# A change to a kernel

A Trainium2 kernel in raw Bass. Each change is traced through the code before it is run; then its result is given, and at the end why.

## The inputs

From the reference program:

~~~python
D_MODEL = 1024
BATCH = 1
SEQ = 512
DEPTH = 2
N_MIXERS = 2
N_MLSTM_LAYERS = (DEPTH + N_MIXERS - 1) // N_MIXERS
N_ATTN_LAYERS = DEPTH // N_MIXERS
MLSTM_HEADS = 4
MLSTM_QK_DIM = D_MODEL // (2 * MLSTM_HEADS)
MLSTM_V_DIM = D_MODEL // MLSTM_HEADS
MLSTM_CHUNK = 128
MLSTM_N_GATES = 4 * MLSTM_HEADS
MLSTM_IN_WIDTH = 2 * MLSTM_HEADS * MLSTM_QK_DIM + 2 * D_MODEL + MLSTM_N_GATES
FGATE_BIAS_LO = 3.0
FGATE_BIAS_HI = 6.0
ATTN_HEAD_DIM = 64
ATTN_Q_HEADS = D_MODEL // ATTN_HEAD_DIM
ATTN_KV_HEADS = 4
ATTN_GROUP = ATTN_Q_HEADS // ATTN_KV_HEADS
WINDOW = 128
ATTN_BLOCK = 128
ATTN_IN_WIDTH = (ATTN_Q_HEADS + 2 * ATTN_KV_HEADS) * ATTN_HEAD_DIM
ROPE_THETA = 10000.0
D_FF = -(-(8 * D_MODEL) // (3 * 256)) * 256
EPS = 1e-6
N_HEADS_A = 8
HEAD_DIM_A = 64
KV_LATENT = 256
IDX_HEADS = 8
IDX_DIM = 64
TOPK_MAX = 256
Q_BLOCK = 128
SSM_D_INNER = 1024
SSM_HEADS = 16
SSM_HEAD_DIM = SSM_D_INNER // SSM_HEADS
SSM_GROUPS = 2
SSM_STATE = 128
SSM_CONV = 4
SSM_CHUNK = 128
def setup_inputs(seed=0):
    out = dict(first_inputs(seed))
    for name, value in second_inputs(seed + 1).items():
        if name != "x":
            out[name + "_2"] = value
    return out
def setup_inputs(seed=0):
    import zlib
    import numpy as np
    out = dict(_drawn_inputs(seed))
    spreads = {}
    factors = {'attn_sink': 8.0,
     'l0_kv_norm_2': 8.0,
     'l0_ssm_norm_2': 2.859,
     'l0_ffn_norm_2': 3.407,
     'l1_conv_norm_2': 2.698,
     'l1_ffn_norm_2': 6.102,
     'final_norm_2': 2.826}
    for name, (base, spread) in spreads.items():
        noise = np.random.default_rng([zlib.crc32(name.encode()), seed]).standard_normal(out[name].shape)
        drawn = base * np.exp(spread * noise) if base else spread * noise
        out[name] = __import__('jax').numpy.asarray(drawn.astype(out[name].dtype))
    for name, factor in factors.items():
        out[name] = (out[name] * factor).astype(out[name].dtype)
    return out
~~~

## The kernel

This version passes the check below. Parts that the changes do not touch are left out, as marked.

~~~python
from contextlib import ExitStack
import numpy as np
import concourse.bass as bass
from concourse import mybir
F32 = mybir.dt.float32
F32R = mybir.dt.float32r
BF16 = mybir.dt.bfloat16
I32 = mybir.dt.int32
ALU = mybir.AluOpType
ACT = mybir.ActivationFunctionType
AX_X = mybir.AxisListType.X
ds = bass.ds
P = 128
S = 512
# ... lines 15 to 22 left out
MH, MDK, MDV = 4, 128, 256
AH, AKV, AHD, WINDOW = 16, 4, 64, 128
# ... lines 25 to 27 left out
def build(nc, A, out, stop_after=99):
    def rows(w, kt0, nk, c0, n):
        return w[kt0 * P:(kt0 + nk) * P, c0:c0 + n].rearrange("(k p) n -> p k n", p=P)
    panels, groups = [], []
    first_panel, first_group = {}, {}
# ... lines 33 to 57 left out
    panel(w, 0, engine="dve", parts=[(0, g0, MH), (32, g0 + 2 * MH, MH), (P, g0 + MH, MH), (P + 32, g0 + 3 * MH, MH)])
# ... lines 59 to 75 left out
    for j in range(4):
        parts = []
        for t in (2 * j, 2 * j + 1):
            for half in range(2):
                head = 8 * (t // 4) + 4 * half + t % 4
# ... lines 81 to 87 left out
    panel(w, 0, engine="dve", parts=[(0, o_ik, HDA), (HDA, o_ik, HDA), (P, o_iw, NHA), (P + 32, o_dt, SH)])
# ... lines 89 to 121 left out
    group_panel, n = [], 0
# ... lines 123 to 139 left out
    drained_at = [None] * len(groups)
    emptied = {"act": 0, "dve": 0, "gate": 0}
    for g, (_, e) in enumerate(groups):
        if e in emptied:
            emptied[e] += 1
            drained_at[g] = (e, emptied[e])
    for name, norm in OUT_NORM.items():
        for c in range(D // PW):
            drained_at[first_group[name] + c] = ("stream", 4 * norm + c + 1)
    for j in range(6):
        drained_at[first_group["s_xbc"] + j] = ("conv", 2 * j + 2)
    for name in FFN:
        for j in range(NPAIR):
            drained_at[first_group[name + "_up"] + 2 * j + 1] = ("unit", unit_of[name] + j + 1)
    ctx = ExitStack()
    with ctx:
        def sem(name):
            return ctx.enter_context(nc.semaphore(name))
# ... lines 158 to 161 left out
        def put(name, shape, dt=F32):
            size = int(np.prod(shape[1:])) * (2 if dt == BF16 else 4)
            t = nc.alloc_sbuf_tensor_at(name, shape, dt, offset=cursor[0])
            cursor[0] = (cursor[0] + size + 63) // 64 * 64
            assert cursor[0] <= top, (name, cursor[0] - top)
            return t
# ... lines 168 to 174 left out
        sq = put("sq", [P, 2, S])
        tmp = put("tmp", [P, 2, S])
        rstd = put("rstd", [P, S])
        ident = put("ident", [P, P])
        ones = put("ones", [P, P])
        cols = put("cols", [P, 98])
        cols2 = put("cols2", [P, 84])
# ... lines 182 to 189 left out
        wrow = put("wrow", [98, P])
        wrow2 = put("wrow2", [84, P])
# ... lines 192 to 207 left out
        w_q = put("w_q", [P, AH, S], F32R)
        w_khi = put("w_khi", [P, AKV, S], F32R)
        w_klo = put("w_klo", [P, AKV, S], F32R)
        w_v = put("w_v", [P, NT, AKV * AHD])
        w_o = put("w_o", [P, NT, AH * AHD])
        w_mask = put("w_mask", [P, 3 * P])
        w_sink = put("w_sink", [P, AH])
# ... lines 215 to 222 stand in the diff
        w_ang = put("w_ang", [P, S])
        w_int = put("w_int", [P, S], I32)
        w_perm = put("w_perm", [P, P])
# ... lines 226 to 280 left out
        bank = ctx.enter_context(nc.psum_tensor("bank", [P, 8, 512], F32))
        SUM = 7
        SCORE_BANKS = (0, 1, 6, 7)
        w_landed = [sem(f"w_landed{i}") for i in range(2)]
        hi_split = sem("hi_split")
        lo_split = sem("lo_split")
        w_used = sem("w_used")
# ... lines 288 to 293 stand in the diff
        t_ready = sem("t_ready")
        t_hi = sem("t_hi")
        t_lo = sem("t_lo")
        drained = {"act": sem("drained_act"), "dve": sem("drained_dve"), "stream": x_upd, "unit": t_ready,
# ... lines 298 to 301 left out
        dve_chain = sem("dve_chain")
# ... lines 303 to 305 left out
        par_in = sem("par_in")
# ... lines 307 to 309 left out
        cols_done = sem("cols_done")
# ... lines 311 to 341 left out
        w_rot = sem("w_rot")
        w_rope = sem("w_rope")
# ... lines 344 to 370 left out
        drained["conv"] = s_sems["conv"]
        OFF = [0, 512, 896, 1152]
# ... lines 373 to 375 left out
        def spaced(n):
            return n - sum(1 for a in AT_ONCE if a < n)
        def q_head(r, t, half):
            tile = 2 * (r - 1) + t
            return 8 * (tile // 4) + 4 * half + tile % 4
        chained = {"dve": 0, "act": 0, "pool": 0}
        chain_sem = {"dve": dve_chain, "act": act_chain, "pool": pool_chain}
        def link(eng, who, ins):
            chained[who] += 1
            ins.then_inc(chain_sem[who], 1)
            eng.wait_ge(chain_sem[who], chained[who])
        NPAR = 16 * 16
# ... lines 388 to 427 left out
        def _(pe):
            def xn(k):
                return xn_hi[:, k, :], xn_lo[:, k, :]
            def wait_pair(g):
                if g >= 2:
                    e, c = drained_at[g - 2]
                    pe.wait_ge(drained[e], c)
# ... lines 435 to 457 left out
            def project(name, count, unit=None, by_token=False):
                for i in range(count):
                    g = first_group[name] + i
                    wait_pair(g)
                    if by_token:
                        products_by_token(group_panel[g], g)
                    else:
                        products(group_panel[g], KD, 0, xn, g, unit=unit if i == 0 else None)
            def norm_sum(n):
# ... lines 467 to 479 stand in the diff
            def out_proj(name, norm, rhs, unit, kts=((0, KD),)):
                for c in range(D // PW):
                    g = first_group[name] + c
                    wait_pair(g)
                    for i, (kt0, nk) in enumerate(kts):
                        products(group_panel[g] + i, nk, kt0, rhs, g, i == 0, i == len(kts) - 1,
                                 unit=unit if c == 0 else None)
            def ffn(name):
# ... lines 488 to 492 left out
                def half(j, i, first=False):
                    if i == 0:
                        if dg or not first:
                            pe.wait_ge(drained["gate"], j + dg)
# ... lines 497 to 661 left out
            def turn_out(o, unit, count, out_sem, value):
                pe.wait_ge(out_sem, value)
                for k in range(count):
                    if k >= 2:
                        pe.wait_ge(t_lo, unit + k - 1)
                    for t in range(NT):
                        mm = pe.transpose(bank[:, k % 2, t * P:(t + 1) * P], o[:, t, k * P:(k + 1) * P], ident[:])
                    mm.then_inc(t_ready, 1)
                pe.wait_ge(t_lo, unit + count)
# ... lines 671 to 680 stand in the diff
                pe.wait_ge(w_factor, 1)
                for t in range(NT):
# ... lines 683 to 688 stand in the diff
                    wait_pair(g)
                    products(group_panel[g], KD, 0, xn, g)
                    if j >= 1:
                        rotate(j)
                rotate(4)
                g = first_group["a_out"]
# ... lines 695 to 700 stand in the diff
            def renorm():
                norm_sum(5)
            def sparse_and_scan():
# ... lines 704 to 707 left out
                for t in range(NT):
                    mm = pe.transpose(bank[:, 6, t * 48:(t + 1) * 48], s_row[:, 0, t * P:(t + 1) * P], ident[0:48, 0:48])
                mm.then_inc(q["iwt"], 1)
                pe.wait_ge(q["rows"], 5)
                pe.wait_ge(q["iwc"], 1)
                for t in range(NT):
                    pe.transpose(bank[:, 6, (2 * t) * 48:(2 * t + 1) * 48], s_row[:, 1, t * P:(t + 1) * P], ident[0:48, 0:48])
                    mm = pe.transpose(bank[:, 6, (2 * t + 1) * 48:(2 * t + 2) * 48], s_run[:, OFF[t]:OFF[t] + P],
                                      ident[0:48, 0:48])
# ... lines 717 to 727 left out
                pe.wait_ge(q["sq"], 1)
# ... lines 729 to 735 left out
                for i in range(8):
# ... lines 737 to 742 left out
                    mm.then_inc(q["kv"], 1)
# ... lines 744 to 780 left out
                def head(h):
# ... lines 782 to 794 left out
                for h in range(SH):
                    if h + 1 < SH:
                        spread(h + 1)
                    head(h)
# ... lines 799 to 804 left out
            def short_conv():
                for j in range(12):
                    g = first_group["c_in"] + j
                    wait_pair(g)
                    products(group_panel[g], KD, 0, xn, g, unit=unit_of["n7"] if j == 0 else None)
                    if j == 0:
# ... lines 811 to 819 stand in the diff
                    pe.wait_ge(x_upd, (k - 4) // 2 + 1)
# ... lines 821 to 826 stand in the diff
            if "f0" in todo:
                ffn("f0")
            if "a" in todo:
# ... lines 830 to 850 left out
        def _(act):
            def split_hi(n):
# ... lines 853 to 856 left out
                act.activation(w_hi[n % 2][:, 0:nk, :], w_raw[n % 2][:, 0:nk, :], ACT.Copy).then_inc(hi_split, 1)
# ... lines 858 to 860 left out
            def wait_group(g):
                act.wait_ge(w_used, group_panel[g] + groups[g][0])
            def pair(g):
                return bank[:, 2 * (g % 2):2 * (g % 2) + 2, :]
            def unit_hi(u, dst):
                act.wait_ge(t_ready, u + 1)
                act.activation(dst, tmp[:, u % 2, :], ACT.Copy).then_inc(t_hi, 1)
            def squares(r):
# ... lines 869 to 875 stand in the diff
                    act.wait_ge(sum_closed, r // 4)
                c = 2 * (r % 4)
                act.activation(sq[:], xT[:, c:c + 2, :], ACT.Square).then_inc(sq_done, 1)
            def root(n):
                act.wait_ge(sum_closed, n + 1)
                act.activation(rstd[:], bank[:, SUM, :], ACT.Sqrt, bias=eps_col[:, 0:1], scale=1.0 / D)\
# ... lines 882 to 886 left out
            def weighted_units(n, last, beside=False):
                if not beside:
                    act.wait_ge(w_used, last + 1)
                for k in range(KD):
                    unit_hi(unit_of[f"n{n}"] + k, xn_hi[:, k, :])
                    if k == 5:
                        squares(4 * n + 3)
                next_hi(last)
            def ffn(name):
# ... lines 896 to 898 left out
                def pairs(j, first=False):
                    act.wait_ge(w_landed[n % 2], j * 16 + (landed_at[n] + 16))
                    act.wait_ge(w_used, j * 2 + (n + 1))
                    act.activation(w_hi[n % 2][:], w_raw[n % 2][:], ACT.Copy).then_inc(hi_split, 1)
                    if first:
                        root(nrm)
                    act.wait_ge(drained["gate"], j + (dg + 1))
                    act.activation(sq[:], sq[:], ACT.Silu).then_inc(silu_done, 1)
                    act.wait_ge(t_ready, j + (u + 1))
                    act.activation(a_hi[:, ds(j * 2, 2), :], tmp[:], ACT.Copy).then_inc(t_hi, 1)
                    act.wait_ge(w_landed[(n + 1) % 2], j * 16 + (landed_at[n + 1] + 16))
                    act.wait_ge(w_used, j * 2 + (n + 2))
                    act.activation(w_hi[(n + 1) % 2][:], w_raw[(n + 1) % 2][:], ACT.Copy).then_inc(hi_split, 1)
# ... lines 912 to 924 left out
            def mlstm():
                norm(0)
                for j in range(2):
                    g = first_group["m_q"] + j
                    wait_group(g)
                    act.activation(m_qT[:, 2 * j:2 * j + 2, :], pair(g), ACT.Copy, scale=float(MDK) ** -0.5)\
                       .then_inc(drained["act"], 1)
# ... lines 932 to 945 left out
                for j in range(2):
                    g = first_group["m_k"] + j
                    wait_group(g)
                    act.activation(m_kT[:, 2 * j:2 * j + 2, :], pair(g), ACT.Copy).then_inc(drained["act"], 1)
# ... lines 950 to 952 left out
                for j in range(4):
                    g = first_group["m_o"] + j
                    wait_group(g)
                    act.activation(m_oT[:, 2 * j:2 * j + 2, :], pair(g), ACT.Sigmoid).then_inc(drained["act"], 1)
# ... lines 957 to 997 left out
            def attention(quads, m, q):
# ... lines 999 to 1010 left out
                def copy(e):
# ... lines 1012 to 1016 left out
                    act.activation(m["pt"][e % 2][:, 0:nb, :], bank[:, 2 + e % 2, 0:u["n"]].rearrange("p (j t) -> p j t", t=P),
                                   ACT.Copy).then_inc(q["pt_act"], 1)
# ... lines 1019 to 1028 left out
            def turn_out(unit, count, hi):
                for k in range(count):
                    act.wait_ge(t_ready, unit + k + 1)
                    act.activation(hi[:, k, :], bank[:, k % 2, :], ACT.Copy).then_inc(t_hi, 1)
            def window_attention():
                act.wait_ge(w_used, first_panel["a_k"])
                act.dma_start(w_int[:], A["positions"][0].partition_broadcast(P)).then_inc(w_par, 16)
                act.dma_start(w_freq[:], A["inv_freq"]).then_inc(w_par, 16)
# ... lines 1037 to 1057 stand in the diff
                    if r >= 1:
                        turned_hi(r - 1)
                    next_hi(group_panel[g])
                raw_pair(first_group["a_k"], 0)
                root(2)
                act.wait_ge(w_arg, 1)
                act.activation(w_cos[:], w_cos[:], ACT.Sin).then_inc(w_trig, 1)
                act.wait_ge(w_arg, 2)
                act.activation(w_sin[:], w_sin[:], ACT.Sin).then_inc(w_trig, 1)
                next_hi(first_panel["a_v"])
# ... lines 1068 to 1072 left out
                for c in range(3):
                    squares(12 + c)
# ... lines 1075 to 1080 left out
            def sparse_and_scan():
# ... lines 1082 to 1100 left out
                def queries(name, dst, done):
                    for j in range(2):
                        g = first_group[name] + j
                        wait_group(g)
                        act.activation(dst[:, 2 * j:2 * j + 2, :], pair(g), ACT.Copy).then_inc(drained["act"], 1)
                        act.wait_ge(drained["act"], drained_at[g][1])
# ... lines 1107 to 1117 left out
                act.activation(sq[:], pair(g), ACT.Square).then_inc(q["sq"], 1)
                act.activation(s_ckv[:], pair(g), ACT.Copy).then_inc(drained["act"], 1)
                next_hi(group_panel[g])
                act.wait_ge(q["sum"], 1)
                act.activation(rstd[:], bank[:, 6, :], ACT.Sqrt, bias=eps_col[:, 0:1], scale=1.0 / LAT).then_inc(q["std"], 1)
                queries("s_q", s_qT, "q")
                for i in range(8):
                    act.wait_ge(q["kv"], i + 1)
                    dst = s_kT[:, i, :] if i < 4 else s_v[:, i - 4, :]
                    act.activation(dst, bank[:, 4 + i % 2, :], ACT.Copy).then_inc(q["kvd"], 1)
                act.wait_ge(q["score"], len(INDEX))
                for j in range(6):
# ... lines 1130 to 1133 left out
                    for t in range(2):
                        k = 2 * j + t
                        act.activation(s_acc[:, t, :], pair(g)[:, t, :], ACT.Identity, scale=cols2[:, 36 + k:37 + k],
                                       bias=cols2[:, 48 + k:49 + k]).then_inc(q["tap"], 1)
# ... lines 1138 to 1142 left out
                for j in range(4):
                    g = first_group["s_z"] + j
                    wait_group(g)
                    act.activation(s_z[:, 2 * j:2 * j + 2, :], pair(g), ACT.Silu).then_inc(drained["act"], 1)
# ... lines 1147 to 1154 left out
                def decays(h):
                    if h >= 2:
                        act.wait_ge(q["y"], h - 1)
                    for i, parts in enumerate((((0, 0),), ((1, 0), (3, 384)), ((2, 0),))):
                        x = 3 * h + i
                        act.wait_ge(q["bc"], x + 1)
                        for j, o in parts:
                            n = S - j * P
                            last = act.activation(s_dec[h % 2][:, OFF[j]:OFF[j] + n], bank[:, x % 4, o:o + n], ACT.Exp,
                                                  bias=s_col[:, j, 1, 32 + h:33 + h])
                        last.then_inc(q["dec"], 1)
                def square_y(t):
# ... lines 1167 to 1169 left out
                    act.activation(sq[:, t % 2, :], s_xbc[:, t, :], ACT.Square).then_inc(q["ysq"], 1)
# ... lines 1171 to 1189 left out
            def short_conv():
                for j in range(4):
# ... lines 1192 to 1195 left out
                    act.activation(c_gate[:], pair(g), ACT.Copy).then_inc(drained["act"], 1)
# ... lines 1197 to 1203 left out
                for c in range(3):
                    squares(32 + c)
# ... lines 1206 to 1209 left out
            for src in (A["norm_mix_w"][0], A["norm_ffn_w"][0], A["norm_mix_w"][1], A["norm_ffn_w"][1],
                        A["norm_final_w"], A["l0_attn_norm_2"], A["l0_ffn_norm_2"], A["l1_conv_norm_2"],
                        A["l1_ffn_norm_2"], A["final_norm_2"], A["mlstm_norm_w"][0], A["l0_ssm_norm_2"]):
                act.dma_start(wrow[r:r + KD, :], src.rearrange("(k p) -> k p", p=P)).then_inc(par_in, 16)
                r += KD
            act.dma_start(wrow[r:r + 2, :], A["l0_kv_norm_2"].rearrange("(k p) -> k p", p=P)).then_inc(par_in, 16)
            act.dma_start(wrow2[0:48, :], A["l0_conv_w_2"].rearrange("t (k p) -> (t k) p", p=P)).then_inc(par_in, 16)
            act.dma_start(wrow2[48:60, :], A["l0_conv_b_2"].rearrange("(k p) -> k p", p=P)).then_inc(par_in, 16)
            act.dma_start(wrow2[60:84, :], A["l1_conv_w_2"].rearrange("t (k p) -> (t k) p", p=P)).then_inc(par_in, 16)
            for d in range(2):
                for which in range(2):
# ... lines 1221 to 1231 stand in the diff
            if "a" in todo:
                window_attention()
            if "f1" in todo:
# ... lines 1235 to 1247 left out
        def _(dve):
            def split_lo(n):
                dve.wait_ge(hi_split, n + 1)
                nk = panels[n][0]
                dve.tensor_tensor(w_lo[n % 2][:, 0:nk, :], w_raw[n % 2][:, 0:nk, :],
                                  w_hi[n % 2][:, 0:nk, :].bitcast(F32), ALU.subtract).then_inc(lo_split, 1)
            def next_lo(n):
                if n + 2 < NPAN:
                    split_lo(n + 2)
            def wait_group(g):
                dve.wait_ge(w_used, group_panel[g] + groups[g][0])
            def pair(g):
                return bank[:, 2 * (g % 2):2 * (g % 2) + 2, :]
            def unit_lo(u, hi, lo):
                dve.wait_ge(t_hi, u + 1)
                dve.tensor_tensor(lo, tmp[:, u % 2, :], hi.bitcast(F32), ALU.subtract).then_inc(t_lo, 1)
            def add_stream(g, c):
# ... lines 1265 to 1270 stand in the diff
                u = unit_of[f"n{n}"]
                for k in range(KD + 1):
                    if k < KD:
                        if u + k >= 2:
                            dve.wait_ge(t_lo, u + k - 1)
                        dve.scalar_tensor_tensor(out=tmp[:, (u + k) % 2, :], in0=xT[:, k, :],
                                                 scalar=cols[:, 8 * n + k:8 * n + k + 1], in1=rstd[:],
# ... lines 1278 to 1280 left out
            def weighted_units(n, g, last, beside=False):
                u = unit_of[f"n{n}"]
                def unit(k):
                    dve.wait_ge(t_lo, u + k - 1)
                    dve.tensor_scalar(tmp[:, (u + k) % 2, :], xT[:, k, :], cols[:, 8 * n + k:8 * n + k + 1], None,
# ... lines 1286 to 1296 left out
            def ffn(name):
# ... lines 1298 to 1301 left out
                def pairs(j, first=False):
# ... lines 1303 to 1309 left out
                    dve.tensor_tensor(sq[:], pair(g), factor, ALU.mult).then_inc(drained["gate"], 1)
# ... lines 1311 to 1313 left out
                    dve.tensor_tensor(tmp[:], sq[:], pair(g + 1), ALU.mult).then_inc(up_read, 1)
                    dve.wait_ge(up_read, j + (ds_ + 1))
                    dve.tensor_tensor(tmp[:], tmp[:], factor, ALU.mult).then_inc(t_ready, 1)
# ... lines 1317 to 1334 left out
            def mlstm():
# ... lines 1336 to 1338 left out
                for d in range(2):
                    r = 32 * d
                    last = dve.tensor_tensor(small[:, 40 + MH * d:40 + MH * (d + 1)], ident[:, r:r + MH],
                                             ident[:, 64 + r:64 + r + MH], ALU.add)
                    link(dve, "dve", last)
                for i in range(2 * MH):
                    dve.tensor_scalar(m_sel[:, i, :], ones[0:100, :], small[0:100, 40 + i:41 + i], -1.0,
# ... lines 1346 to 1354 left out
                for d in range(2):
                    last = dve.tensor_scalar(m_row[rr[d], 1, :], bank[rr[d], b + 1, :], m_bg[rr[d], 1:2], 0.0,
                                             ALU.add, ALU.min)
                    dve.tensor_scalar(m_row[rr[d], 2, :], bank[rr[d], b, :], m_bg[rr[d], 0:1], None, ALU.add)
                link(dve, "dve", dve.engine_nop())
                dve.engine_nop().then_inc(drained["dve"], 1)
# ... lines 1361 to 1366 stand in the diff
                for d in range(2):
                    link(dve, "dve", dve.tensor_tensor(m_row[rr[d], 2, :], m_row[rr[d], 2, :], m_row[rr[d], 1, :], ALU.subtract))
                for d in range(2):
                    link(dve, "dve", dve.tensor_tensor_scan(way(m_row[rr[d], 3, :], d), way(m_row[rr[d], 2, :], d),
                                                            way(m_row[rr[d], 2, :], d), 0.0, ALU.max, ALU.max))
                for d in range(2):
                    dve.tensor_tensor(m_row[rr[d], 1, :], m_row[rr[d], 1, :], m_row[rr[d], 3, :], ALU.add).then_inc(m_gates, 1)
                for d in range(2):
                    link(dve, "dve", dve.tensor_copy(m_max[rr[d], :], m_row[rr[d], 3, :]))
# ... lines 1376 to 1382 stand in the diff
                    g = first_group["m_v"] + j
                    wait_group(g)
                    dve.tensor_copy(m_v[:, :, j, 0:MDV], pair(g).rearrange("p b (t n) -> p (b t) n", t=2))\
                       .then_inc(drained["dve"], 1)
                    next_lo(group_panel[g])
                for j in range(4):
                    next_lo(first_panel["m_o"] + j)
# ... lines 1390 to 1406 left out
                def numerator(h, i):
# ... lines 1408 to 1422 left out
                    dve.scalar_tensor_tensor(out=hs, in0=bank[:, b + 1, 0:MDV], scalar=rec[:, 1:2], in1=hs,
                                             op0=ALU.mult, op1=ALU.add).then_inc(m_hsum, 1)
                    dve.engine_nop().then_inc(m_rel, 1)
                def mean_square(h):
                    o = 4 + 4 * (h % 2)
                    dve.wait_ge(m_ss, NT * (h + 1))
                    dve.tensor_scalar(small[:, 24 + 4 * (h % 2):28 + 4 * (h % 2)], small[:, o:o + 4], 1.0 / MDV, EPS,
                                      ALU.mult, ALU.add).then_inc(m_ms, 1)
                def scale(h):
                    dve.wait_ge(m_rs, h + 1)
                    for t in range(NT):
                        last = dve.tensor_scalar(m_hs[:, h % 2, t, :], m_hs[:, h % 2, t, :],
                                                 small[:, 32 + 4 * (h % 2) + t:33 + 4 * (h % 2) + t], None, ALU.mult)
                    last.then_inc(m_hn, 1)
# ... lines 1437 to 1529 left out
            def window_attention():
# ... lines 1531 to 1535 left out
                for b in range(4):
                    dve.memset(w_sign[b * 32:(b + 1) * 32, :], 1.0 if b % 2 else -1.0)
                    last = dve.tensor_copy(w_perm[:, b * 32:(b + 1) * 32], ident[:, (b ^ 1) * 32:((b ^ 1) + 1) * 32])
                last.then_inc(w_ready, 1)
# ... lines 1540 to 1543 left out
                for turn, shift, dst in ((0.25, np.pi / 2, w_cos), (0.0, 0.0, w_sin)):
# ... lines 1545 to 1550 left out
                    dve.tensor_scalar(dst[:], w_t2[:], -PI, None, ALU.max).then_inc(w_arg, 1)
                    if dst is w_cos:
                        dve.wait_ge(w_arg, 1)
                        next_lo(first_panel["a_k"])
                dve.wait_ge(w_arg, 2)
                dve.wait_ge(std_done, 3)
                dve.reciprocal(rstd[:], rstd[:]).then_inc(w_factor, 1)
                dve.wait_ge(w_factor, 1)
                g = first_group["a_v"]
# ... lines 1560 to 1562 left out
                dve.tensor_tensor(w_v[:], pair(g).rearrange("p b (t n) -> p (b t) n", t=2),
                                  w_rcol[:].unsqueeze(2).to_broadcast([P, NT, PW]), ALU.mult).then_inc(drained["dve"], 1)
                next_lo(first_panel["a_v"])
                dve.wait_ge(w_trig, 2)
                link(dve, "dve", dve.tensor_tensor(w_cos[:], w_cos[:], rstd[:], ALU.mult))
                link(dve, "dve", dve.scalar_tensor_tensor(out=w_sin[:], in0=w_sin[:], scalar=w_sign[:, 0:1], in1=rstd[:],
# ... lines 1569 to 1601 stand in the diff
                for c in range(3):
                    add_stream(first_group["a_out"] + c, c)
                    next_lo(first_panel["a_out"] + c)
                weighted_units(3, first_group["a_out"] + 3, first_panel["a_out"] + 3)
            def renorm():
                dve.wait_ge(std_done, 5)
                link(dve, "dve", dve.reciprocal(rstd[:], rstd[:]))
                for c in range(4):
                    for k in (2 * c, 2 * c + 1):
# ... lines 1611 to 1616 stand in the diff
                norm(5)
                g = first_group["s_misc"]
                dve.wait_ge(q["zero"], 1)
# ... lines 1620 to 1622 left out
                dve.tensor_copy(s_row[32:48, 0, :], bank[32:48, 2 * (g % 2) + 1, :]).then_inc(drained["dve"], 1)
                dve.wait_ge(drained["dve"], drained_at[g][1])
                dve.engine_nop().then_inc(q["row"], 1)
                next_lo(group_panel[g])
                next_lo(first_panel["s_iq"])
# ... lines 1628 to 1631 left out
                link(dve, "dve", dve.tensor_scalar(s_row[r, 2, :], s_row[r, 0, :], s_par[r, 0:1], 0.0, ALU.add, ALU.max))
                dve.tensor_tensor(s_row[r, 1, :], s_row[r, 1, :], s_row[r, 2, :], ALU.add).then_inc(q["rows"], 1)
                dve.wait_ge(q["rows"], 1)
                link(dve, "dve", dve.tensor_scalar(s_row[r, 2, :], s_row[r, 1, :], s_par[r, 2:3], -1.0, ALU.mult, ALU.mult))
                for j in range(NT):
                    n = S - j * P
                    dve.tensor_tensor_scan(s_run[r, OFF[j]:OFF[j] + n], ones[r, 0:1].to_broadcast([16, n]), s_row[r, 2, j * P:S],
                                           0.0, ALU.mult, ALU.add).then_inc(q["rows"], 1)
# ... lines 1640 to 1649 left out
                for i, (c, h) in enumerate(INDEX):
# ... lines 1651 to 1655 left out
                    else:
                        dve.scalar_tensor_tensor(out=x, in0=s_relu[:, i % 2, 0:n], scalar=s_iw[:, c, h:h + 1], in1=x,
                                                 op0=ALU.mult, op1=ALU.add).then_inc(q["score"], 1)
# ... lines 1659 to 1681 left out
                dve.wait_ge(drained["act"], drained_at[first_group["s_ckv"]][1])
                for t in range(2):
                    dve.scalar_tensor_tensor(out=s_ckv[:, t, :], in0=s_ckv[:, t, :], scalar=cols[:, 96 + t:97 + t],
                                             in1=rstd[:], op0=ALU.mult, op1=ALU.mult).then_inc(q["norm"], 1)
# ... lines 1686 to 1689 left out
                for j in range(6):
                    g = first_group["s_xbc"] + j
                    for tap in (2, 1, 0):
                        sh = 3 - tap
                        for t in range(2):
# ... lines 1695 to 1697 left out
                            last = dve.scalar_tensor_tensor(out=s_acc[:, t, sh:S], in0=pair(g)[:, t, 0:S - sh],
# ... lines 1699 to 1702 left out
                            else:
                                last.then_inc(q["conv"], 1)
# ... lines 1705 to 1708 left out
                dve.tensor_copy(s_identb[:], ident[:]).then_inc(q["sel"], 1)
# ... lines 1710 to 1714 left out
                dve.wait_ge(q["rows"], 5)
# ... lines 1716 to 1738 left out
                def gate(t):
                    dve.wait_ge(q["y"], 2 * t + 2)
                    dve.scalar_tensor_tensor(out=s_xbc[:, t, :], in0=s_xbc[:, t, :], scalar=s_par[:, 8 + t:9 + t],
                                             in1=bank[:, 4 + t % 2, :], op0=ALU.mult, op1=ALU.add).then_inc(q["yd"], 1)
# ... lines 1743 to 1768 left out
            def short_conv():
                for j in range(4):
# ... lines 1771 to 1777 left out
                    dve.wait_ge(drained["act"], drained_at[g][1])
                    dve.tensor_tensor(c_u[:], c_gate[:], pair(g + 1), ALU.mult).then_inc(drained["dve"], 1)
                    dve.wait_ge(drained["dve"], drained_at[g + 1][1])
# ... lines 1781 to 1784 left out
                    for tap in (2, 1, 0):
                        sh = 2 - tap
                        for t in range(2):
                            k = 2 * j + t
                            wcol = cols2[:, 60 + 8 * tap + k:61 + 8 * tap + k]
                            if tap == 2:
                                last = dve.tensor_scalar(c_acc[:, t, :], c_u[:, t, :], wcol, None, ALU.mult)
                            else:
                                last = dve.scalar_tensor_tensor(out=c_acc[:, t, sh:S], in0=c_u[:, t, 0:S - sh], scalar=wcol,
# ... lines 1794 to 1798 left out
                    for t in range(2):
                        last = dve.tensor_tensor(tmp[:, (u + t) % 2, :], c_acc[:, t, :], pair(g + 2)[:, t, :], ALU.mult)
                    last.then_inc(drained["dve"], 1)
                    dve.wait_ge(drained["dve"], drained_at[g + 2][1])
                    for t in range(2):
                        b = (u + t) % 2
                        dve.tensor_tensor(tmp[:, b, :], tmp[:, b, :], rstd[:], ALU.mult).then_inc(t_ready, 1)
                    for t in range(2):
                        unit_lo(u + t, c_hi[:, 2 * j + t, :], c_lo[:, 2 * j + t, :])
                    next_lo(group_panel[g] + 2)
                for c in range(3):
                    add_stream(first_group["c_out"] + c, c)
                    next_lo(first_panel["c_out"] + c)
                weighted_units(8, first_group["c_out"] + 3, first_panel["c_out"] + 3, beside=True)
# ... lines 1813 to 1827 stand in the diff
                ffn("f0")
            if "a" in todo:
                window_attention()
# ... lines 1831 to 1843 left out
            link(dve, "dve", dve.reciprocal(rstd[:], rstd[:]))
# ... lines 1845 to 1856 left out
        def _(pool):
            pool.memset(ones[:], 1.0).then_inc(consts, 1)
# ... lines 1859 to 1884 left out
            def add_squares(n):
                for c in range(3):
                    pool.wait_ge(sq_done, 4 * n + c + 1)
                    if c == 0:
                        pool.tensor_tensor(rstd[:], sq[:, 0, :], sq[:, 1, :], ALU.add).then_inc(sq_added, 1)
                    else:
                        pool.wait_ge(sq_added, 3 * spaced(n) + c)
                        link(pool, "pool", pool.tensor_tensor(rstd[:], rstd[:], sq[:, 0, :], ALU.add))
                        pool.tensor_tensor(rstd[:], rstd[:], sq[:, 1, :], ALU.add).then_inc(sq_added, 1)
# ... lines 1894 to 1897 left out
            if "a" in todo:
                pool.wait_ge(sum_closed, 3)
# ... lines 1900 to 1909 left out
            if "s" in todo:
                q = s_sems
                pool.wait_ge(sum_closed, 6)
# ... lines 1913 to 1940 left out
def layout(inputs):
# ... lines 1942 to 1944 left out
    half = AHD // 2
# ... lines 1946 to 1960 left out
~~~

## The check

Each version is built for the chip and then run in the instruction-level simulator with its race detector on. The run must end, and the outputs must be finite and agree with the reference within bounds. A version can fail by a data race, a semaphore race, a deadlock, NaN or inf, wrong values, a read of memory that it has not written, or a refusal by the build. The simulator fills memory that was never written with NaN and refuses most reads of bytes that still belong to an earlier tile. The race detector takes semaphore waits and drains, with what follows from them, as order. Queue order serves between TensorE's matmuls and transposes, except in the row-tile case below; on another engine it does not order a compute instruction's write after an earlier compute instruction's read, whatever the distance. It also counts as data races, when nothing orders them, two engines on one PSUM bank and 32-partition quadrant, reads included; two matmuls from different row tiles of one tiling mode into one bank and quadrant; and two Pool instructions in which different Q7 cores both read or both write the same 16 partitions, the cores being counted from each operand's start partition. A wait on an engine's compute instruction covers its earlier compute instructions. Most reads of SBUF or PSUM bytes last written under another tensor's name are refused, padding included.

## Change 1, to the kernel above

~~~diff
--- before.py
+++ after.py
@@ -215,8 +215,8 @@
         w_rcol = put("w_rcol", [P, NT])
         w_st = put("w_st", [P, 96])
         w_tail = cursor[0]
-        w_raw2 = put("w_raw2", [P, 2, S])
-        w_t1 = put("w_t1", [P, 2, S])
+        w_raw2 = put("w_raw2", [P, 4, S])
+        w_t1 = put("w_t1", [P, 4, S])
         w_t2 = put("w_t2", [P, S])
         w_cos = put("w_cos", [P, S])
         w_sin = put("w_sin", [P, S])
@@ -288,6 +288,7 @@
         x_upd = sem("x_upd")
         sq_done = sem("sq_done")
         sq_added = sem("sq_added")
+        sq_paired = sem("sq_paired")
         sq_summed = sem("sq_summed")
         sum_closed = sem("sum_closed")
         std_done = sem("std_done")
@@ -467,13 +468,13 @@
                 if n >= 1:
                     pe.wait_ge(std_done, n)
                 if n in AT_ONCE:
-                    for c in range(3):
-                        pe.wait_ge(sq_done, 4 * n + c + 1)
-                        pe.matmul(bank[:, SUM, :], ones[:], sq[:, 0, :], start=c == 0, stop=False)
-                        pe.matmul(bank[:, SUM, :], ones[:], sq[:, 1, :], start=False, stop=False).then_inc(sq_summed, 1)
-                else:
-                    pe.wait_ge(sq_added, 3 * spaced(n) + 3)
-                    pe.matmul(bank[:, SUM, :], ones[:], rstd[:], start=True, stop=False)
+                    for c in range(4):
+                        pe.wait_ge(sq_paired, 4 * (n - spaced(n)) + c + 1)
+                        pe.matmul(bank[:, SUM, :], ones[:], tmp[:, c % 2, :], start=c == 0, stop=c == 3)\
+                          .then_inc(sq_summed if c < 3 else sum_closed, 1)
+                    return
+                pe.wait_ge(sq_added, 3 * spaced(n) + 3)
+                pe.matmul(bank[:, SUM, :], ones[:], rstd[:], start=True, stop=False)
                 pe.wait_ge(sq_done, 4 * n + 4)
                 pe.matmul(bank[:, SUM, :], ones[:], sq[:, 0, :], start=False, stop=False)
                 pe.matmul(bank[:, SUM, :], ones[:], sq[:, 1, :], start=False, stop=True).then_inc(sum_closed, 1)
@@ -671,10 +672,11 @@
             def window_attention():
                 def rotate(r):
                     for t in range(2):
+                        slot = 2 * (r % 2) + t
                         pe.wait_ge(w_rawd, 2 * r + t + 1)
-                        if r >= 1:
-                            pe.wait_ge(w_rope, 2 * (r - 1) + t + 1)
-                        pe.matmul(bank[:, 4 + t, :], w_perm[:], w_raw2[:, t, :], start=True, stop=True).then_inc(w_rot, 1)
+                        if r >= 2:
+                            pe.wait_ge(w_rope, 2 * (r - 2) + t + 1)
+                        pe.matmul(bank[:, 4 + slot, :], w_perm[:], w_raw2[:, slot, :], start=True, stop=True).then_inc(w_rot, 1)
                 project("a_k", 1, unit=unit_of["n2"])
                 norm_sum(2)
                 project("a_v", 1, by_token=True)
@@ -683,6 +685,8 @@
                     mm = pe.transpose(bank[:, 6, t * P:(t + 1) * P], rstd[:, t * P:(t + 1) * P], ident[:])
                 mm.then_inc(w_fturned, 1)
                 pe.wait_ge(w_ready, 1)
+                g = first_group["a_v"]
+                pe.wait_ge(drained["dve"], drained_at[g][1])
                 rotate(0)
                 for j in range(4):
                     g = first_group["a_q"] + j
@@ -695,6 +699,7 @@
                 wait_pair(g)
                 wait_pair(g + 1)
                 pe.wait_ge(w_qklo, 6)
+                pe.wait_ge(w_rope, 8)
                 attention(w_quads, w_names, w_sem, before=lambda Q: Q == 8 and pe.wait_ge(w_qklo, 10))
                 turn_out(w_o, unit_of["a_h"], KD, w_sem["out"], len(w_quads))
                 out_proj("a_out", 3, xn, unit_of["a_h"])
@@ -811,9 +816,6 @@
                         norm_sum(7)
                 out_proj("c_out", 8, lambda k: (c_hi[:, k, :], c_lo[:, k, :]), unit_of["c_h"])
             pe.wait_ge(consts, 5)
-            pe.wait_ge(par_in, NPAR)
-            pe.transpose(bank[:, 4, 0:98], wrow[:], ident[0:98, 0:98])
-            pe.transpose(bank[:, 5, 0:84], wrow2[:], ident[0:84, 0:84]).then_inc(started, 1)
             pe.wait_ge(x_in, 16)
             for k in range(KD):
                 if k >= 4:
@@ -821,6 +823,9 @@
                 for t in range(NT):
                     mm = pe.transpose(bank[:, k % 4, t * P:(t + 1) * P], x_tok[:, t, k * P:(k + 1) * P], ident[:])
                 mm.then_inc(xt_turned, 1)
+            pe.wait_ge(par_in, NPAR)
+            pe.transpose(bank[:, 4, 0:98], wrow[:], ident[0:98, 0:98])
+            pe.transpose(bank[:, 5, 0:84], wrow2[:], ident[0:84, 0:84]).then_inc(started, 1)
             norm_sum(0)
             pe.wait_ge(x_upd, 4)
             mlstm()
@@ -869,7 +874,7 @@
                 act.wait_ge(x_upd, r + 1)
                 n = r // 4
                 if r % 4 and n in AT_ONCE:
-                    act.wait_ge(sq_summed, 3 * (n - spaced(n)) + r % 4)
+                    act.wait_ge(sq_paired, 4 * (n - spaced(n)) + r % 4)
                 elif r % 4:
                     act.wait_ge(sq_added, 3 * spaced(n) + r % 4)
                 elif r:
@@ -1037,21 +1042,22 @@
                 act.dma_start(w_sink[:], A["attn_sink"][0].partition_broadcast(P)).then_inc(w_par, 16)
                 def turned_hi(r):
                     for t in range(2):
+                        slot = 2 * (r % 2) + t
                         act.wait_ge(w_rope, 2 * r + t + 1)
                         for half in range(2):
                             rows = slice(64 * half, 64 * half + 64)
                             if r == 0:
                                 for out_rows in (slice(0, 64), slice(64, 128)):
-                                    last = act.activation(w_khi[out_rows, 2 * t + half, :], w_t1[rows, t, :], ACT.Copy)
+                                    last = act.activation(w_khi[out_rows, 2 * t + half, :], w_t1[rows, slot, :], ACT.Copy)
                             else:
-                                last = act.activation(w_q[rows, q_head(r, t, half), :], w_t1[rows, t, :], ACT.Copy)
+                                last = act.activation(w_q[rows, q_head(r, t, half), :], w_t1[rows, slot, :], ACT.Copy)
                         last.then_inc(w_qkhi, 1)
                 def raw_pair(g, r):
                     wait_group(g)
-                    if r >= 1:
-                        act.wait_ge(w_rope, 2 * r)
+                    if r >= 2:
+                        act.wait_ge(w_rope, 2 * (r - 1))
                     for t in range(2):
-                        ins = act.activation(w_raw2[:, t, :], bank[:, 2 * (g % 2) + t, :], ACT.Copy)
+                        ins = act.activation(w_raw2[:, 2 * (r % 2) + t, :], bank[:, 2 * (g % 2) + t, :], ACT.Copy)
                         ins.then_inc(w_rawd, 1)
                     act.wait_ge(w_rawd, 2 * r + 2)
                     act.nop().then_inc(drained["act"], 1)
@@ -1221,11 +1227,11 @@
                     o = 2 * MH * d + MH * which
                     act.dma_start(m_bg[32 * d:32 * d + MH, which:which + 1],
                                   A["mlstm_b_gate"][0, o:o + MH].rearrange("(h a) -> h a", a=1)).then_inc(bg_in, 16)
+            for r in range(4):
+                squares(r)
             split_hi(0)
             split_hi(1)
             act.wait_ge(bg_in, 64)
-            for r in range(4):
-                squares(r)
             mlstm()
             if "f0" in todo:
                 ffn("f0")
@@ -1265,6 +1271,11 @@
                 wait_group(g)
                 dve.tensor_tensor(xT[:, 2 * c:2 * c + 2, :], pair(g), xT[:, 2 * c:2 * c + 2, :], ALU.add)\
                    .then_inc(x_upd, 1)
+            def pair_squares(n, c):
+                dve.wait_ge(sq_done, 4 * n + c + 1)
+                if c >= 2:
+                    dve.wait_ge(sq_summed, 3 * (n - spaced(n)) + c - 1)
+                dve.tensor_tensor(tmp[:, c % 2, :], sq[:, 0, :], sq[:, 1, :], ALU.add).then_inc(sq_paired, 1)
             def norm(n):
                 dve.wait_ge(std_done, n + 1)
                 link(dve, "dve", dve.reciprocal(rstd[:], rstd[:]))
@@ -1361,6 +1372,7 @@
                 dve.wait_ge(m_soft, 2)
                 for d in range(2):
                     link(dve, "dve", dve.tensor_tensor(m_row[rr[d], 0, :], m_row[rr[d], 1, :], m_row[rr[d], 0, :], ALU.subtract))
+                next_lo(group_panel[g])
                 for d in range(2):
                     link(dve, "dve", dve.tensor_tensor_scan(way(m_row[rr[d], 1, :], d), way(m_row[rr[d], 4, :], d),
                                                             way(m_row[rr[d], 0, :], d), 0.0, ALU.mult, ALU.add))
@@ -1376,7 +1388,6 @@
                 for d in range(2):
                     dve.tensor_tensor(m_max[64 + 32 * d:64 + 32 * d + MH, :], m_row[rr[d], 3, :],
                                       m_max[rr[d], :].bitcast(F32), ALU.subtract).then_inc(m_selr, 1)
-                next_lo(group_panel[g])
                 for j in range(2):
                     next_lo(first_panel["m_k"] + j)
                 for j in range(4):
@@ -1569,33 +1580,37 @@
                                                           op0=ALU.mult, op1=ALU.mult))
                 def rope(r):
                     for t in range(2):
+                        slot = 2 * (r % 2) + t
                         dve.wait_ge(w_rawd, 2 * r + t + 1)
-                        dve.tensor_tensor(w_t1[:, t, :], w_raw2[:, t, :], w_cos[:], ALU.mult)
+                        dve.tensor_tensor(w_t1[:, slot, :], w_raw2[:, slot, :], w_cos[:], ALU.mult)
                         dve.wait_ge(w_rot, 2 * r + t + 1)
-                        link(dve, "dve", dve.tensor_tensor(w_t2[:], bank[:, 4 + t, :], w_sin[:], ALU.mult))
-                        dve.tensor_tensor(w_t1[:, t, :], w_t1[:, t, :], w_t2[:], ALU.add).then_inc(w_rope, 1)
+                        link(dve, "dve", dve.tensor_tensor(w_t2[:], bank[:, 4 + slot, :], w_sin[:], ALU.mult))
+                        dve.tensor_tensor(w_t1[:, slot, :], w_t1[:, slot, :], w_t2[:], ALU.add).then_inc(w_rope, 1)
                         dve.wait_ge(w_rope, 2 * r + t + 1)
                 def turned_lo(r):
                     for t in range(2):
+                        slot = 2 * (r % 2) + t
                         dve.wait_ge(w_qkhi, 2 * r + t + 1)
                         for half in range(2):
                             rows, across = slice(64 * half, 64 * half + 64), slice(64 - 64 * half, 128 - 64 * half)
                             if r == 0:
                                 kv = 2 * t + half
                                 for out_rows in (rows, across):
-                                    last = dve.tensor_tensor(w_klo[out_rows, kv, :], w_t1[rows, t, :],
+                                    last = dve.tensor_tensor(w_klo[out_rows, kv, :], w_t1[rows, slot, :],
                                                              w_khi[rows, kv, :].bitcast(F32), ALU.subtract)
                             else:
                                 head = q_head(r, t, half)
-                                last = dve.tensor_tensor(w_q[across, head, :], w_t1[rows, t, :],
+                                last = dve.tensor_tensor(w_q[across, head, :], w_t1[rows, slot, :],
                                                          w_q[rows, head, :].bitcast(F32), ALU.subtract)
                         last.then_inc(w_qklo, 1)
                     dve.wait_ge(w_qklo, 2 * r + 2)
                 rope(0)
                 for j in range(4):
                     next_lo(first_panel["a_q"] + j)
-                    turned_lo(j)
+                    if j < 3:
+                        turned_lo(j)
                     rope(j + 1)
+                turned_lo(3)
                 turned_lo(4)
                 attention(w_quads, w_names, w_sem)
                 turn_out(unit_of["a_h"], KD, xn_hi, xn_lo)
@@ -1611,6 +1626,9 @@
                         last = dve.scalar_tensor_tensor(out=xT[:, k, :], in0=xT[:, k, :], scalar=cols[:, 32 + k:33 + k],
                                                         in1=rstd[:], op0=ALU.mult, op1=ALU.mult)
                     last.then_inc(x_upd, 1)
+                    if c:
+                        pair_squares(5, c - 1)
+                pair_squares(5, 3)
                 dve.wait_ge(x_upd, 24)
             def sparse_and_scan():
                 q = s_sems
@@ -1813,15 +1831,18 @@
             dve.memset(eps_col[:], EPS).then_inc(zeroed, 1)
             dve.memset(m_v[:, :, :, MDV:MDV + 1], 1.0).then_inc(zeroed, 1)
             dve.memset(half_col[:], -0.5).then_inc(zeroed, 1)
-            split_lo(0)
-            split_lo(1)
-            dve.wait_ge(started, 1)
-            dve.tensor_copy(cols[:], bank[:, 4, 0:98]).then_inc(cols_done, 1)
-            dve.tensor_copy(cols2[:], bank[:, 5, 0:84]).then_inc(cols_done, 1)
             for r in range(4):
                 dve.wait_ge(xt_turned, 2 * r + 2)
                 b = (2 * r) % 4
                 dve.tensor_copy(xT[:, 2 * r:2 * r + 2, :], bank[:, b:b + 2, :]).then_inc(x_upd, 1)
+                if r:
+                    pair_squares(0, r - 1)
+            pair_squares(0, 3)
+            dve.wait_ge(started, 1)
+            dve.tensor_copy(cols[:], bank[:, 4, 0:98]).then_inc(cols_done, 1)
+            dve.tensor_copy(cols2[:], bank[:, 5, 0:84]).then_inc(cols_done, 1)
+            split_lo(0)
+            split_lo(1)
             dve.wait_ge(cols_done, 2)
             mlstm()
             if "f0" in todo:
~~~

### Trace

1. The hunks in order.
 - `w_raw2` and `w_t1` grow to `[P, 4, S]`.
 - `sq_paired` is a new semaphore.
 - PE `norm_sum` for `AT_ONCE` norms now makes four matmuls from `tmp[:, c % 2, :]` into bank 7.
 - PE `rotate` uses slots 0 to 3 and banks 4 to 7. New waits are `drained["dve"]` before `rotate(0)` and `w_rope >= 8` before `attention`.
 - The `wrow` and `wrow2` transposes move behind the `x_tok` transposes.
 - ACT `squares` waits on `sq_paired`. `turned_hi` and `raw_pair` use slots. The startup squares precede `split_hi(0)`.
 - DVE gains `pair_squares` at startup and in `renorm`. `next_lo` moves in mlstm. `rope` and `turned_lo` use slots, `turned_lo(3)` follows `rope(4)`, and the startup order changes.

2. Space. Each grown buffer goes from 4096 to 8192 bytes per partition, 8192 bytes more in all. `put` asserts against `top`. The value of `top` and most allocations are left out, so no total can be formed. Visible attention buffers come to about 70 KiB before `w_tail`, and the tail is now about 26.5 KiB. Nothing printed shows an overflow.

3. Which norms are `AT_ONCE`? Its line is left out, but `pair_squares` is called for 0 and 5 only. With {0, 5}, `n - spaced(n)` is 0 for n=0 and 1 for n=5. The PE waits for `sq_paired` 1..4 and then 5..8, and DVE increments four per norm. `sq_summed` still rises three per norm and `sum_closed` once, so `squares(4)` and `squares(24)` keep their values 1 and 6.

4. `tmp` slots within a norm. Pair 2 overwrites slot 0 after `sq_summed >= 3i+1`, which matmul 0 gives. Pair 3 overwrites slot 1 after `3i+2`, which matmul 1 gives. The later overwrite by `norm(n)` waits `std_done`, which follows ACT `root`, which waits `sum_closed` from matmul 3. PE's reads are therefore finished.

5. `sq` reuse. `squares(r)` with r%4=1 waits `sq_paired >= 4i+1`, so pair 0 has read `sq`; the values for 2 and 3 match likewise. The next norm's square waits `sum_closed`, and that matmul waited for the fourth pair.

6. Startup run by hand.
 - DVE r=0: `xt_turned >= 2`, copy, `x_upd`=1. ACT `squares(0)` gives `sq_done`=1.
 - DVE r=1: copy, `x_upd`=2, pair 0. ACT can then run `squares(1)`.
 - PE k=4 needs `x_upd >= 1` and k=6 needs 2; both arrive without `sq_summed`.
 - DVE r=2: pair 1. DVE r=3: copy, then pair 2 needs `sq_done` 3 and `sq_summed` 1.
 - By then PE has issued all eight groups of transposes, waits `par_in`, and enters `norm_sum(0)`. The sixteen parameter DMAs (12+1+3) are issued on ACT before its squares, so 256 is reached.
 - Pair 3, `started` and the `cols` copies follow. No cycle appears.

7. Is the protection for banks 4 and 5 lost? Earlier, `x_upd` followed the `cols` copies, so PE's `x_upd >= 4` covered them. Now it does not. `split_lo(0)` stands behind both copies on DVE, and mlstm products need the low halves of panel 0; that wait lies in omitted product code, though the split has no other purpose. The normalised units come later still: `dve.wait_ge(cols_done, 2)` precedes DVE `mlstm()`. `eps_col` is still written before the `x_upd` increments that ACT awaits.

8. `renorm`. Is `tmp` free at pair 0 of n=5? `link(... reciprocal ...)` comes first and covers earlier DVE reads; ACT reads are ordered by DVE's `t_hi` waits. DVE c=1 raises `x_upd` to 22 and waits `sq_done >= 21`, needing only `x_upd` 21 and `sum_closed` 5. Pair 2 waits `sq_summed` 4 and pair 3 waits 5; PE gets there after `std_done >= 5`. ACT rewrites `rstd` only after `sum_closed` 6, behind every DVE read of it.

9. The moved `next_lo(group_panel[g])`. `g` does not change between the two places. It waits for the matching `hi_split`. A cycle would need ACT to await `m_gates` or `m_selr` before that split. ACT's gate lines 932 to 945 are omitted. DVE already has `m_soft`, and the panel feeding the gates is consumed, so the printed lines show no cycle. The split touches no `m_row` bytes.

10. Banks 6 and 7 in `rotate(1)`, which has no `w_rope` wait. Bank 6 held the turned factor, read by DVE before the `a_v` multiply; `pe.wait_ge(drained["dve"], drained_at[g][1])` covers that. Bank 7 held the sum, read by ACT `root(2)`; DVE waited `std_done` 3 before `w_factor`, and PE waited `w_factor`. The new `drained` wait makes no cycle, because PE issues `w_fturned` before it.

11. Slot reuse.
 - `raw_pair(2)` waits `w_rope >= 2`, covering rope(0) and, through `w_rot`, PE's reads. `raw_pair(4)` waits 6, covering rope(2).
 - `rotate(2)` waits 1 and 2; `rotate(4)` waits 5 and 6.
 - `rope(2)` rewrites `w_t1` slots 0 and 1 after `turned_lo(0)` waited `w_qklo` 2, itself behind `w_qkhi`. `rope(3)` follows `turned_lo(1)`, and `rope(4)` follows `turned_lo(2)`. Deferring `turned_lo(3)` leaves slots 2 and 3 untouched by `rope(4)`.
 - `w_t2` is reused only after the wait on `w_rope`.

12. Progress in that loop. DVE's `next_lo(a_q+j)` needs ACT's `next_hi`, after `turned_hi(j)`, which needs `w_rope >= 2j+2`. For j=0 `rope(0)` gave 2, for j=3 `rope(3)` gave 8. `rope(4)` needs `w_rot` 9 and 10, and `rotate(4)` needs only `w_rope` 6 and `w_rawd` 10. This closes.

13. Entry to attention. Score banks 6 and 7 were last read by rope(3), ending at `w_rope` 8, which PE awaits. Rope(4) reads banks 4 and 5, as it did before. `w_qklo` still rises in the order 7, 8, 9, 10. `w_tail` hints at an overlay in omitted lines: a buffer ACT writes early could now meet `w_t1` slots that `turned_lo(3)` or `turned_lo(4)` reads. The code that would decide it is omitted.

14. Weighing. No printed line yields a race, cycle or wrong value. The riskiest new access is `rotate(1)` into banks 6 and 7, closed by the `a_v` drained wait and the `w_factor` wait. Remaining doubt is space, the overlay and the omitted ACT gate order. The forecast is a pass.

Verdict before the run: it passes the check (chance of passing: 82 in 100).

### Result

The version passed the check.

## Why change 1 passed

A near version failed with a data race:

~~~text
PsumBankConflict: PSUM bank conflict (core 0): DVE READ(bank) and the earlier PE WRITE(bank) both use PSUM bank 6, partitions 0-31, and nothing orders them: the earlier instruction is PE instruction #3136 and engine DVE is only synchronized with PE instructions through #3127.
Prior Instruction I-2892 :  PE Matmult out=[dt.float32@bank_set+3072:[[4096, 128], [1, 256]]] in=[dt.float32r@w_klo_90_set:[[2048, 128], [1, 256]], dt.float32r@w_q_88_set+1024:[[8192, 128], [1, 128]]] start_tensor_calc=False stop_tensor_calc=True tile_size=(128, 128) tile_position=(0, 0)  update:S[w_scores]++1
[cut]
~~~

From that version to this one:

~~~diff
--- before.py
+++ after.py
@@ -700,4 +700,5 @@
                 wait_pair(g + 1)
                 pe.wait_ge(w_qklo, 6)
+                pe.wait_ge(w_rope, 8)
                 attention(w_quads, w_names, w_sem, before=lambda Q: Q == 8 and pe.wait_ge(w_qklo, 10))
                 turn_out(w_o, unit_of["a_h"], KD, w_sem["out"], len(w_quads))
~~~

The riskiest place is the entry to `attention`. `rotate` now writes `bank[:, 4 + slot, :]`, so odd rotations use banks 6 and 7, and `SCORE_BANKS = (0, 1, 6, 7)` holds both.

On DVE, `turned_lo(2)` raises `w_qklo` to 6 before `rope(3)` reads those banks. The wait `pe.wait_ge(w_qklo, 6)` therefore does not cover `rope(3)`. `rotate(4)` waits for `w_rope` 5 and 6 only, which is `rope(2)`.

The added `pe.wait_ge(w_rope, 8)` is met when the second add of `rope(3)` completes, after both of its bank reads. `rope(4)` reads banks 4 and 5, which are not score banks.

The near version lacks exactly this line. Its message names a PE write at element 3072, which is bank 6 (3072 / 512), from `w_klo` and `w_q` with an update of `w_scores`: a score matmul. The DVE reader is likely `rope(3)` with t = 0; its instruction is cut. In the kernel before the change, `rotate` used only banks 4 and 5, so that conflict could not arise.

The rule comes from the check and the message: two engines on one PSUM bank and quadrant need an order. The Trainium skill's page "PSUM — Partial Sum Buffer" reports a hardware error for such overlap on trn2. Neither version was run on a chip here.

The trace in hindsight. The forecast was right. Step 13 decided it: "last read by rope(3), ending at `w_rope` 8, which PE awaits". It did not work out that `w_qklo` 6 stops at `turned_lo(2)`, and step 14 ranked `rotate(1)` as the riskiest access instead of this one.



Step 3 assumed `AT_ONCE` is {0, 5}. Steps 2, 7, 9, 10 and 13 leaned on left-out lines: space, the product waits, ACT's gate order, the factor read of bank 6, and a possible overlay at `w_tail`. The pass settles these doubts for the build and simulator only.

To carry over. When double buffering moves PSUM traffic into banks that a later phase also writes, check that the phase's entry wait covers the last reader of those banks, and not merely an earlier instruction on the same engine.
